# A change to a kernel

A Trainium2 kernel in Tile. Each change is traced through the code before it is run; then its result is given, and at the end why.

## The inputs

From the reference program:

~~~python
D_MODEL = 1024
BATCH = 1
SEQ = 256
DEPTH = 2
HEAD_DIM = 64
BRANCH_WIDTH = D_MODEL
N_BRANCH = 3
SSM_INNER = BRANCH_WIDTH
SSM_HEAD_DIM = 64
SSM_HEADS = SSM_INNER // SSM_HEAD_DIM
SSM_GROUPS = 4
SSM_HEADS_PER_GROUP = SSM_HEADS // SSM_GROUPS
SSM_STATE = 128
SSM_CONV_DIM = SSM_INNER + 2 * SSM_GROUPS * SSM_STATE
CONV_WIDTH = 4
SSD_CHUNK = 128
SWA_HEADS = BRANCH_WIDTH // HEAD_DIM
SWA_KV_HEADS = 4
SWA_GROUP = SWA_HEADS // SWA_KV_HEADS
SWA_WINDOW = 128
SWA_BLOCK = 128
FOX_HEADS = BRANCH_WIDTH // HEAD_DIM
FOX_BLOCK = 128
ROPE_THETA = 10000.0
NORM_EPS = 1e-6
IN_SIZES = (SSM_CONV_DIM, SSM_INNER, SSM_HEADS,
            SWA_HEADS * HEAD_DIM, SWA_KV_HEADS * HEAD_DIM, SWA_KV_HEADS * HEAD_DIM, BRANCH_WIDTH,
            FOX_HEADS * HEAD_DIM, FOX_HEADS * HEAD_DIM, FOX_HEADS * HEAD_DIM, FOX_HEADS, BRANCH_WIDTH,
            N_BRANCH * D_MODEL)
N_IN = sum(IN_SIZES)
DEPTH_2 = 1
MEM_LEN = 256
SSM_WIDTH = 512
SSM_GROUP = 16
SSM_STATE_2 = 64
def setup_inputs(seed=0):
    out = dict(first_inputs(seed))
    for name, value in second_inputs(seed + 1).items():
        if name != "x":
            out[name + "_2"] = value
    return out
def setup_inputs(seed=0):
    import zlib
    import numpy as np
    out = dict(_drawn_inputs(seed))
    spreads = {}
    factors = {'sinks': 3.731,
     'g_mem_2': 8.0,
     'lam_re_2': 64.0,
     'log_dt_2': 173.504,
     'c_im_2': 28.816,
     'g_q_2': 26.126,
     'g_k_2': 35.378,
     'g_qm_2': 6.594,
     'g_km_2': 7.961,
     'b_group_2': 52.976,
     'b_expert_2': 36.951,
     'lam_im_2': 8.0,
     'b_re_2': 8.0,
     'b_im_2': 8.0,
     'c_re_2': 8.0,
     'w_glu_2': 4.385,
     'g_ffn_2': 6.909}
    for name, (base, spread) in spreads.items():
        noise = np.random.default_rng([zlib.crc32(name.encode()), seed]).standard_normal(out[name].shape)
        drawn = base * np.exp(spread * noise) if base else spread * noise
        out[name] = __import__('jax').numpy.asarray(drawn.astype(out[name].dtype))
    for name, factor in factors.items():
        out[name] = (out[name] * factor).astype(out[name].dtype)
    return out
~~~

## The kernel

This version passes the check below. Parts that the changes do not touch are left out, as marked.

~~~python
import math
from contextlib import ExitStack, contextmanager
import numpy as np
import concourse.bass as bass
import concourse.tile as tile
from concourse import mybir
from concourse._compat import with_exitstack
import concourse._compat as _compat
def _warn_once_fixed(msg, *args, **kwargs):
    kwargs.pop("level", None)
_compat.warn_once_per_call_stack = _warn_once_fixed
_compat.log.warn_once_per_call_stack = _warn_once_fixed
# ... lines 13 to 20 left out
OP = mybir.AluOpType
AX = mybir.AxisListType
# ... lines 23 to 34 left out
OFF1 = {}
# ... lines 36 to 39 left out
    OFF1[_n] = _o
    _o += _s
def host_consts():
# ... lines 43 to 45 left out
    masks = np.zeros((3, 128, 128), np.float32)
# ... lines 47 to 98 left out
def tile_model(ctx: ExitStack, tc: tile.TileContext, I: dict, out: bass.AP):
    nc = tc.nc
    V, S, G, T = nc.vector, nc.scalar, nc.gpsimd, nc.tensor
    const = ctx.enter_context(tc.tile_pool(name="const", bufs=1))
    wp = ctx.enter_context(tc.tile_pool(name="wp", bufs=2))
    psum = ctx.enter_context(tc.tile_pool(name="psum", bufs=1, space=PS))
# ... lines 105 to 112 left out
    def wtile(shape, dt, name, bufs=2):
        return (scope[0] if name in common else scope[-1]).tile(shape, dt, name=name, bufs=bufs)
    @contextmanager
    def scoped(name):
        with tc.tile_pool(name=name, bufs=2) as p:
# ... lines 118 to 120 left out
    def mm(o, l, r, start, stop):
        T.matmul(o, l, r, start=start, stop=stop)
    x = const.tile([128, 2, 1024], F32, name="x")
    ident = const.tile([128, 128], F32, name="ident")
# ... lines 125 to 132 left out
    ident_r = const.tile([128, 128], F32R, name="ident_r")
# ... lines 134 to 139 left out
    def late_consts():
        S.copy(ident_r, ident)
        V.tensor_add(sel_r, ident[:, 0:64], ident[:, 64:128])
        S.mul(negsel_r, sel_r.bitcast(F32), -1.0)
        nc.sync.dma_start(rsign, I["c_rsign"])
        masks = wtile([128, 3, 128], F32, name="th")
        nc.sync.dma_start(masks, I["c_masks"].rearrange("m p n -> p m n"))
        S.copy(mask_r[:, 0, :], masks[:, 0, :])
        S.copy(mask_r[:, 1, :], masks[:, 1, :])
        S.copy(mask_r[:, 2, :], masks[:, 0, :])
        S.copy(mask_r[:, 3, :], masks[:, 2, :])
# ... lines 151 to 173 left out
    def wsplit(raw, n):
        scount[0] += 1
        hi, lo = (f() for f in halves[scount[0] % len(halves)])
        S.copy(hi[:, :, :n], raw[:, :, :n])
        (G if share[0] and scount[0] % share[0] == 0 else V).tensor_sub(
            lo[:, :, :n], raw[:, :, :n], hi[:, :, :n].bitcast(F32))
        return hi, lo
    def packed(ps, raw, xT):
        hi, lo = (w.rearrange("p a (b n) -> p (a b) n", b=4) for w in wsplit(raw, 512))
        for K in range(8):
            xh, xl = xT[K // 4]
            mm(ps, hi[:, K, :], xh[:, K % 4, :], K == 0, False)
            mm(ps, lo[:, K, :], xh[:, K % 4, :], False, False)
            mm(ps, hi[:, K, :], xl[:, K % 4, :], False, K == 7)
    def proj_tok(xT, src, c0, n, evict, KT=8):
        hv = wload(src, c0, n, KT)
        ps = [psum.tile([128, 512], F32, name="proj", bufs=3) for _ in range(2)]
        for i, (hi, lo) in enumerate(hv):
            for t in range(2):
                tt = slice(t * 128, t * 128 + 128)
                for j in range(2):
                    K = 2 * i + j
                    xh, xl = xT[K // 4]
                    k = K % 4
                    mm(ps[t][:, :n], xh[:, k, tt], hi[:, j, :n], K == 0, False)
                    mm(ps[t][:, :n], xh[:, k, tt], lo[:, j, :n], False, False)
                    mm(ps[t][:, :n], xl[:, k, tt], hi[:, j, :n], False, K == KT - 1)
        for t in range(2):
            evict(t, ps[t][:, :n])
    def proj_fm(xT, src, c0, n, evict, KT=8):
        for b0 in range(0, n // 128, 2):
            ps = [psum.tile([128, 512], F32, name="proj", bufs=3) for _ in range(2)]
            for k0 in range(0, KT, 4):
                hi, lo = (w.rearrange("p a (b n) -> p (a b) n", n=256)
                          for w in wpiece4(src, k0, c0 + b0 * 128))
                xh, xl = xT[k0 // 4]
                for b in range(2):
                    cs = slice(b * 128, b * 128 + 128)
                    for k in range(4):
                        mm(ps[b][:, :256], hi[:, k, cs], xh[:, k, :], k0 + k == 0, False)
                        mm(ps[b][:, :256], lo[:, k, cs], xh[:, k, :], False, False)
                        mm(ps[b][:, :256], hi[:, k, cs], xl[:, k, :], False, k0 + k == KT - 1)
            for b in range(2):
                evict(b0 + b, ps[b][:, :256])
# ... lines 218 to 221 left out
    def unit(claim=False, dt=F32):
        u = act.tile([128, 1024], dt, name="u", bufs=16)
        if claim:
            G.memset(u[:, 0:1].bitcast(F32), 0.0)
        return u
    def merged_tiles():
        return [unit(), unit()]
    def tsplit(src, t, half, scale=1.0):
        hi, lo = half
        tt = slice(t * 128, t * 128 + 128)
        ps = psum.tile([128, 4, 128], F32, name="tp", bufs=2)
        for b in range(4):
            T.transpose(ps[:, b, :], src[:, b * 128:(b + 1) * 128], ident)
        S.activation(hi[:, :, tt], ps, AF.Copy, scale=scale)
        V.scalar_tensor_tensor(lo[:, :, tt], ps, scale, hi[:, :, tt].bitcast(F32), op0=OP.mult, op1=OP.subtract)
    def rstd_of(ss, n, width, eps=EPS):
# ... lines 238 to 240 left out
        G.tensor_tensor(r2[:, :n], r[:, :n], neghalf[:, :n], op=OP.pow)
        return r2
    def norm_rows(xt, w_ap, dst):
        ss = wtile([128, 1], F32, name="ss")
        S.activation(dst, xt, AF.Square, accum_out=ss)
# ... lines 246 to 251 left out
    def normT(src, w_ap, wb=None):
        if wb is None:
            wb = load_row(w_ap, 1024)
        pair = [half_pair(), half_pair()]
        for t in range(2):
            h = unit()
# ... lines 258 to 263 left out
        S.activation(th, ps, AF.Tanh, scale=0.5)
        V.scalar_tensor_tensor(th, th, 1.0, ps, op0=OP.add, op1=OP.mult)
        V.tensor_mul(dst, dst, th)
    def run_steps(order, steps, usual):
        for step in order.split():
            step, _, k = step.partition("/")
            name, *arg = step.split(",")
# ... lines 271 to 308 stand in the diff
                               lsum[:, :nh, None].to_broadcast([128, nh, 512 // nh]), op0=OP.mult, op1=OP.mult)
    def layer(l):
        W = I["w_in"][l]
        if l == 0:
            with tc.high_priority(100000):
                xT = normT(x, None, row0)
            late_consts()
        else:
            xT = normT(x, I["norm_w"][l])
        Rs = RT = negA = cw = None
        def a_steps():
# ... lines 320 to 322 left out
            G.memset(wdf, 0.0)
# ... lines 324 to 328 left out
            for i, nme in enumerate(("dt", "cf")):
                nc.sync.dma_start(w16[:, i], W[:, OFF1[nme]:OFF1[nme] + 16].rearrange("(k p) n -> p k n", p=128))
            for c, nme, bias in rows:
                V.tensor_copy(wdv[:, :, c:c + 16], w16[:, nme == "cf"])
                nc.sync.dma_start(pb[c:c + 16, 0:1], I[bias][l].rearrange("(p o) -> p o", o=1))
# ... lines 334 to 336 left out
            S.activation(pb[:, 1:2], pb[:, 1:2], AF.Exp)
            V.tensor_mul(pb[:, 1:2], pb[:, 1:2], rsign[:, 1:2])
            dps = psum.tile([128, 512], F32, name="proj", bufs=3)
            packed(dps[:, :256], wdf, xT)
# ... lines 341 to 344 left out
            S.activation(a_, dps[:, :256], AF.Abs, bias=pb[:, 0:1])
            S.activation(a_, a_, AF.Exp, scale=-1.0)
# ... lines 347 to 357 left out
            V.tensor_tensor_scan(R, rsign[:, 2:3].to_broadcast([128, 256]), s_, 0.0, op0=OP.mult, op1=OP.add)
            Rs = wtile([128, 256], F32R, name="Rs", bufs=1)
            S.copy(Rs, R)
            V.tensor_sub(Rs[64:128], R[64:128], Rs[64:128].bitcast(F32))
            tp = psum.tile([128, 4, 128], F32, name="tp", bufs=2)
            for t in range(2):
                T.transpose(tp[:, t, :], R[:, t * 128:(t + 1) * 128], ident)
# ... lines 365 to 368 left out
        def a_conv():
# ... lines 370 to 372 left out
            V.memset(cr, 0.0)
            nc.sync.dma_start(cr[0:64], I["conv_w"][l].rearrange("j (b p) -> (j b) p", p=128))
            nc.sync.dma_start(cr[64:80], I["conv_b"][l].rearrange("(b p) -> b p", p=128))
            tp = psum.tile([128, 4, 128], F32, name="tp", bufs=2)
            T.transpose(tp[:, 0, :], cr, ident)
            V.tensor_scalar(cw, tp[:, 0, 0:80].rearrange("p (j b) -> p j b", j=5), 0.5, None, op0=OP.mult)
# ... lines 379 to 396 stand in the diff
        def c_v(c):
            vc[c] = halves2("")
            proj_tok(xT, W, OFF1["cv"] + 512 * c, 512, ev_copy(vc[c]))
        def c_att(g, t):
            if t == 0:
                yc[g] = halves2("claim")
            nS, nh = 128 * (t + 1), 4 // (t + 1)
            pv = psum.tile([128, 512], F32, name="pv", bufs=1)
            lsum = wtile([128, 8], F32, name="lsum")
# ... lines 406 to 417 stand in the diff
                j = 4 * c + b
                a = wtile([128, 256], F32, name="cva")
                S.activation(a, ps, AF.Identity, scale=cw[:, 3, j:j + 1], bias=cw[:, 4, j:j + 1])
                for d in range(1, 4):
                    V.scalar_tensor_tensor(a[:, d:], ps[:, :256 - d], cw[:, 3 - d, j:j + 1], a[:, d:],
                                           op0=OP.mult, op1=OP.add)
                th = wtile([128, 256], F32, name="cvt")
                S.activation(th, a, AF.Tanh)
                V.scalar_tensor_tensor(xs[c][:, b, :], th, 1.0, a, op0=OP.add, op1=OP.mult)
            return f
        def a_x(c):
            xs[c] = unit().rearrange("p (j s) -> p j s", j=4)
            proj_fm(xT, W, OFF1["xbc"] + 512 * c, 512, ev_xbc(c))
        def a_dt(c):
            if "ds" not in Q:
                Q["ds"] = wtile([128, 16], F32, name="dsk")
                nc.sync.dma_start(Q["ds"], bcast_rows(I["d_skip"][l], 16))
            xdt[c], ys[c] = halves2(""), halves2("")
            for t in range(2):
                tp = psum.tile([128, 4, 128], F32, name="tp", bufs=2)
                for j in range(4):
                    T.transpose(tp[:, j, :], xs[c][:, j, t * 128:t * 128 + 128], ident)
                tpv = tp.rearrange("p a (h d) -> p (a h) d", d=64)
                for dst, f in ((xdt, RT[:, t, 16 + 8 * c:24 + 8 * c]), (ys, Q["ds"][:, 8 * c:8 * c + 8])):
                    V.tensor_tensor(dst[c][:, t].rearrange("p (h d) -> p h d", h=8), tpv,
                                    f[:, :, None].to_broadcast([128, 8, 64]), op=OP.mult)
        def a_ssd(c, t):
            if t == 0:
                Q["cbt"] = []
                for g in (2 * c, 2 * c + 1):
                    ps = psum.tile([128, 512], F32, name="sc", bufs=2)
                    mm(ps[:, 0:256], xs[2][:, g, 0:128], xs[3][:, g, :], True, True)
                    mm(ps[:, 256:384], xs[2][:, g, 128:256], xs[3][:, g, 128:256], True, True)
                    cb = wtile([128, 384], F32, name="cbt")
                    S.copy(cb, ps[:, :384])
                    Q["cbt"].append(cb)
            pv = psum.tile([128, 512], F32, name="pv", bufs=1)
            nh = 4 // (t + 1)
            for h0 in range(8 * c, 8 * c + 8, nh):
                ps = psum.tile([128, 512], F32, name="sc", bufs=2)
                pw = ps.rearrange("p (h b l) -> p h b l", h=nh, b=t + 1)
                M = wtile([128, 512], F32, name="P", bufs=2)
                Mv = M.rearrange("p (h b l) -> p h b l", h=nh, b=t + 1)
                for i in range(nh):
                    h = h0 + i
                    rhs = Rs[:, None, t * 128:t * 128 + 128].to_broadcast([128, t + 1, 128])
                    mm(pw[:, i], sel_r[:, h:h + 1].to_broadcast([128, 128]), rhs, i == 0, False)
                mm(pw[:, :, t], ident_r, upper_r[:, None, :].to_broadcast([128, nh, 128]), False, True)
                for i in range(nh):
                    for b in range(t + 1):
                        S.activation(Mv[:, i, b], pw[:, i, b], AF.Exp, bias=negA[:, b, h0 + i:h0 + i + 1])
                cb = Q["cbt"][(h0 - 8 * c) // 4].rearrange("p (b l) -> p b l", b=3)
                E = G if knob[0] and (h0 // nh) % knob[0] == knob[0] - 1 else V
                if t == 0:
                    E.tensor_tensor(Mv[:, :, 0], Mv[:, :, 0], cb[:, 0:1].to_broadcast([128, nh, 128]), op=OP.mult)
                else:
                    E.tensor_tensor(Mv, Mv, cb[:, None, 1:3].to_broadcast([128, nh, 2, 128]), op=OP.mult)
                for i in range(nh):
                    hs = slice((h0 + i - 8 * c) * 64, (h0 + i - 8 * c) * 64 + 64)
                    for b in range(t + 1):
                        mm(pv[:, hs], Mv[:, i, b], xdt[c][:, b, hs], b == 0, b == t)
            V.tensor_add(ys[c][:, t], ys[c][:, t], pv)
        def post_a(c, t):
# ... lines 481 to 483 left out
            for g in range(2):
                S.activation(sq[:, g * 256:(g + 1) * 256], y[:, g * 256:(g + 1) * 256], AF.Square,
                             accum_out=ss[:, g:g + 1])
            r = rstd_of(ss, 2, 4 * 256)
            V.tensor_scalar(r[:, :2], r[:, :2], 0.5, None, op0=OP.mult)
            for g in range(2):
                gs = slice(g * 256, g * 256 + 256)
                V.scalar_tensor_tensor(y[:, gs], y[:, gs], r[:, g:g + 1],
                                       Q["nw"][:, c * 512 + g * 256:c * 512 + g * 256 + 256], op0=OP.mult, op1=OP.mult)
        def b_q(c):
            if not qb:
                qb.update({t: unit() for t in range(2)})
            proj_tok(xT, W, OFF1["bq"] + 512 * c, 512,
                     lambda t, ps: S.mul(qb[t][:, 512 * c:512 * c + 512], ps, 0.125))
        def b_kv():
            Q["kv"] = halves2("")
            proj_tok(xT, W, OFF1["bk"], 512, ev_copy(Q["kv"], S.copy))
        def rope(dst, src, t, nh):
            c = rope_t[:, t, 0, None, :].to_broadcast([128, nh, 32])
            s = rope_t[:, t, 1, None, :].to_broadcast([128, nh, 32])
# ... lines 504 to 506 left out
            E = G if knob[0] else V
            E.tensor_mul(dst[:, :, 0:32], x1, c)
            E.tensor_mul(uv, x2, s)
            E.tensor_sub(dst[:, :, 0:32], dst[:, :, 0:32], uv)
            E.tensor_mul(dst[:, :, 32:64], x2, c)
            E.tensor_mul(uv, x1, s)
# ... lines 513 to 521 stand in the diff
            tt = slice(t * 128, t * 128 + 128)
            qr = unit()
            rope(qr.rearrange("p (h d) -> p h d", h=16), qb[t].rearrange("p (h d) -> p h d", h=16), t, 16)
            kr = wtile([128, 4, 2, 64], F32, name="kr", bufs=1)
            rope(kr[:, :, 0, :], Q["kv"][:, t, 0:256].rearrange("p (h d) -> p h d", h=4), t, 4)
            V.tensor_copy(kr[:, :, 1, :], kr[:, :, 0, :])
            for c in range(2):
                tp = psum.tile([128, 4, 128], F32, name="tp", bufs=2)
                for j in range(4):
                    T.transpose(tp[:, j, :], qr[:, (4 * c + j) * 128:(4 * c + j + 1) * 128], ident)
                S.copy(Q["qT"][c][:, :, tt], tp)
# ... lines 533 to 540 stand in the diff
            sk, kT, qT = Q["sk"], Q["kT"], Q["qT"]
            nS, nh = 128 * (t + 1), 4 // (t + 1)
            pv = psum.tile([128, 512], F32, name="pv", bufs=1)
            lsum = wtile([128, 8], F32, name="lsum")
            def masks(o):
# ... lines 546 to 558 stand in the diff
            if i not in zp:
                zp[i] = [half_pair(), half_pair()]
                if i == 0:
                    Q["nw"] = load_row(I["ssm_norm_w"][l], 1024)
            y = ybr[i][c]
            proj_tok(xT, W, OFF1["abc"[i] + "z"] + 512 * c, 512, lambda t, ps: mul_silu2(y[:, t], ps))
# ... lines 565 to 568 left out
        def gate(i, c):
# ... lines 570 to 574 left out
            proj_tok(xT, W, OFF1["gates"] + 1024 * i + 512 * c, 512, ev_g)
        def pr(i, c):
            if "m" not in Q:
                Q["m"] = merged_tiles()
            cs, gt, first = slice(512 * c, 512 * c + 512), gts[i, c], ("m", c) not in Q
            E = G if knob[0] else V
            Q["m", c] = True
            def ev_p(t, ps):
                m = Q["m"][t][:, cs]
                if first:
# ... lines 585 to 589 left out
        steps = dict(dt=a_steps, cw=a_conv, ck=c_k, cq=c_q, cv=c_v, ca=c_att, ax=a_x, ad=a_dt, as_=a_ssd, bq=b_q, bk=b_kv, br=b_rope, ba=b_att,
                     z=z, g=gate, p=pr)
        run_steps(ORDER1[l], steps, SH1)
        merged = Q["m"]
# ... lines 594 to 598 left out
    def layer_out(l, pair):
        for c in range(2):
            cs = slice(512 * c, 512 * c + 512)
            proj_tok(pair, I["w_out"][l], 512 * c, 512,
                     lambda t, ps: V.tensor_add(x[:, t, cs], x[:, t, cs], ps))
    def sin_args():
        arg = unit()[:, 0:592]
# ... lines 606 to 611 left out
        V.tensor_tensor(ang.rearrange("p (t d) -> p t d", t=2), inv[:, None, :].to_broadcast([128, 2, 32]),
                        pf[:, :, None].to_broadcast([128, 2, 32]), op=OP.mult)
# ... lines 614 to 627 left out
        V.tensor_copy(rows[64:80, :].rearrange("p (a n) -> p a n", a=2), ld[64:80, :, None].to_broadcast([16, 2, 64]))
        tp = psum.tile([128, 4, 128], F32, name="tp", bufs=2)
        T.transpose(tp[:, 0, :], rows, ident)
# ... lines 631 to 646 left out
        for k, step in enumerate((1, 16)):
            G.iota(tsm[:, k], pattern=[[step, 16]], base=0, channel_multiplier=0,
                   allow_small_or_imprecise_dtypes=True)
        w = unit()
# ... lines 651 to 653 left out
        tb = tsm[:, :, None, :].to_broadcast(full)
        def times(dst, src):
            V.tensor_tensor(dst.rearrange("p (k j t) -> p k j t", k=2, j=16), tb,
                            src[:, None, :, None].to_broadcast(full), op=OP.mult)
# ... lines 658 to 665 left out
        V.tensor_scalar(av, av, TWO_PI, None, op0=OP.mult)
# ... lines 667 to 670 left out
        S.activation(cs[:, 256:848], arg, AF.Sin, scale=-1.0, bias=half_pi)
# ... lines 672 to 682 left out
        V.tensor_scalar(t3, t1, 127.0, 8388608.0, op0=OP.add, op1=OP.mult)
# ... lines 684 to 686 left out
        V.scalar_tensor_tensor(dst, t2, 1.0, t3.bitcast(F32), op0=OP.add, op1=OP.mult)
# ... lines 688 to 710 left out
    class S5:
# ... lines 712 to 748 left out
                tp = psum.tile([128, 4, 128], F32, name="tp", bufs=2)
# ... lines 750 to 755 left out
            tp = psum.tile([128, 4, 128], F32, name="tp", bufs=2)
# ... lines 757 to 781 left out
            bu = psum.tile([128, 512], F32, name="sc", bufs=2)
# ... lines 783 to 801 left out
            ps = psum.tile([128, 512], F32, name="pv", bufs=1)
# ... lines 803 to 817 left out
        def glu(self):
# ... lines 819 to 826 left out
            proj_fm([self.hp], I["w_glu_2"][0], 0, 512, ev, KT=4)
            return op_
    def rms_heads(src, nh, hd, grow, dst):
# ... lines 830 to 834 left out
        if hd == 128:
            for h in range(nh):
                S.activation(sq[:, h * hd:(h + 1) * hd], sv[:, h], AF.Square, accum_out=ss[:, h:h + 1])
# ... lines 838 to 840 left out
        else:
            S.activation(sq[:, :n], src, AF.Square)
            V.tensor_reduce(ss[:, :nh], sq[:, :n].rearrange("p (h d) -> p h d", h=nh), axis=AX.X, op=OP.add)
            rs = rstd_of(ss[:, :nh], nh, hd)
            V.tensor_tensor(dv, sv, rs[:, :nh, None].to_broadcast([128, nh, hd]), op=OP.mult)
        V.tensor_tensor(dv, dv, grow[:, None, :].to_broadcast([128, nh, hd]), op=OP.mult)
    def rope2(dst, src, cs, t, nh):
        c, s = (cs[:, k + 512 + 32 * t:k + 544 + 32 * t][:, None, :].to_broadcast([128, nh, 32]) for k in (256, 848))
# ... lines 849 to 857 left out
    def unit_row(ap):
        w = unit()
        nc.sync.dma_start(w, bcast_rows(ap, 1024))
        return w
    def mem_norm():
        mt = [unit(), unit()]
# ... lines 864 to 867 left out
        for t in range(2):
            h = unit()
# ... lines 870 to 873 left out
    def mem_kv(pair):
        kmT = unit().rearrange("p (j s) -> p j s", j=4)
        vm = unit().rearrange("p (t d) -> p t d", t=2)
        gk = load_row(I["g_km_2"][0], 128, name="gkm", bufs=1)
        def ev(t, ps):
            k = wtile([128, 512], F32, name="P")
            rms_heads(ps, 4, 128, gk, k)
            tp = psum.tile([128, 4, 128], F32, name="tp", bufs=2)
            for j in range(4):
                T.transpose(tp[:, j, :], k[:, j * 128:j * 128 + 128], ident)
            S.copy(kmT[:, :, t * 128:t * 128 + 128], tp)
        proj_tok(pair, I["w_mem_kv_2"][0], 0, 512, ev)
        proj_tok(pair, I["w_mem_kv_2"][0], 512, 512, lambda t, ps: S.copy(vm[:, t], ps))
        return kmT, vm
    def final_norm(wb):
        for t in range(2):
            h = unit()
            ss = wtile([128, 1], F32, name="ss")
            S.activation(h, x[:, t], AF.Square, accum_out=ss)
            r = rstd_of(ss, 1, 1024)
            V.scalar_tensor_tensor(x[:, t], x[:, t], r[:, 0:1], wb, op0=OP.mult, op1=OP.mult)
    def block2(pair=None):
        W = I["w_in_2"][0]
        mpair = xT = kmT = vm = u_fm = s5 = wm = wf = par = None
        def memory_norm():
            nonlocal mpair, wf
            mpair = mem_norm()
            if pair is not None:
# ... lines 902 to 911 left out
        def finish_layer():
            if pair is not None:
                layer_out(1, pair)
                final_norm(wf)
        def normed():
            nonlocal xT
            xT = normT(x, None, wm)
        def memory_kv():
            nonlocal kmT, vm
            kmT, vm = mem_kv(mpair)
        def inputs():
            nonlocal u_fm
            u_fm = unit().rearrange("p (q s) -> p q s", q=4)
            proj_fm(xT, W, OFF2["u"], 512, lambda b, ps: S.copy(u_fm[:, b, :], ps))
            s5.start(u_fm)
        gq = load_row(I["g_q_2"][0], 64, name="gq", bufs=1)
        V.tensor_scalar(gq, gq, 0.125, None, op0=OP.mult)
# ... lines 929 to 932 left out
        selm = {}
        qr, qT, iT, kT, vk = [], None, None, None, ()
        vd = wtile([128, 2, 64], F32, name="vd", bufs=1)
        wi = wtile([128, 2, 4], F32, name="wi", bufs=1)
        def ev_kv(t, ps):
# ... lines 938 to 942 left out
            S.copy(vd[:, t], ps[:, 64:128])
# ... lines 944 to 947 left out
            S.copy(kin, ps[:, 384:448])
# ... lines 949 to 951 left out
            S.mul(wi[:, t], ps[:, 448:452], 0.5)
        def ev_q(t, ps):
            qn = wtile([128, 512], F32, name="P")
            rms_heads(ps, 8, 64, gq, qn)
            rope2(qr[t][:, 0:512].rearrange("p (h d) -> p h d", h=8), qn.rearrange("p (h d) -> p h d", h=8), par[0], t, 8)
        def keys():
            nonlocal iT, kT
# ... lines 959 to 965 stand in the diff
                tp = psum.tile([128, 4, 128], F32, name="tp", bufs=2)
# ... lines 967 to 975 stand in the diff
            proj_tok(xT, W, OFF2["q"], 512, ev_q)
            for t in range(2):
                tp = psum.tile([128, 4, 128], F32, name="tp", bufs=2)
                for j in range(4):
                    T.transpose(tp[:, j, :], qr[t][:, j * 128:j * 128 + 128], ident)
                S.copy(qT[:, :, t * 128:t * 128 + 128], tp)
        def positions():
            nonlocal vk
            sb = unit(True)
# ... lines 985 to 988 left out
            kh, kl, valid, isc = (sb[:, 256 * k:256 * k + 256] for k in range(4))
# ... lines 990 to 997 left out
            V.tensor_scalar(tq[:, 1], pq, 4095, None, op0=OP.bitwise_and)
            V.tensor_copy(qf, tq)
            vk = kh, kl, valid, isc, qf
        def select(t):
            kh, kl, valid, isc, qf = vk
            V.tensor_scalar(valid, kh, qf[:, 0, t:t + 1], 8192.0, op0=OP.subtract, op1=OP.mult)
            V.tensor_add(valid, valid, kl)
            V.tensor_scalar(valid, valid, qf[:, 1, t:t + 1], None, op0=OP.is_le)
# ... lines 1006 to 1013 stand in the diff
                    h = 2 * p + a
                    if h == 0:
                        V.tensor_scalar(isc, rl[:, 0:256], wi[:, t, 0:1], None, op0=OP.mult)
                    else:
                        V.scalar_tensor_tensor(isc, rl[:, 256 * a:256 * a + 256], wi[:, t, h:h + 1], isc,
                                               op0=OP.mult, op1=OP.add)
            neg = wtile([128, 256], F32, name="cvt")
            V.tensor_scalar(neg, valid, -NEG, NEG, op0=OP.mult, op1=OP.add)
            V.tensor_mul(isc, isc, valid)
            V.tensor_add(isc, isc, neg)
            m8 = wtile([128, 8], F32, name="m8")
            for r in range(8):
                V.max(m8, isc)
                V.match_replace(isc, m8, isc, -3e38)
            V.scalar_tensor_tensor(isc, isc, -3e38, valid, op0=OP.is_equal, op1=OP.mult)
            sm = wtile([128, 256], F32R, name="selm")
            V.tensor_scalar(sm, isc, -NEG, NEG, op0=OP.mult, op1=OP.add)
            selm[t] = sm
        def dsa(t):
            if t == 0:
                R["dsa"] = half_pair()
            yd = unit()[:, 0:512]
# ... lines 1036 to 1046 stand in the diff
            R["qmT"] = qmT = unit().rearrange("p (j s) -> p j s", j=4)
            def ev_qm(t, ps):
                k = wtile([128, 512], F32, name="P")
                rms_heads(ps, 4, 128, gqm, k)
                tp = psum.tile([128, 4, 128], F32, name="tp", bufs=2)
                for j in range(4):
                    T.transpose(tp[:, j, :], k[:, j * 128:j * 128 + 128], ident)
                S.copy(qmT[:, :, t * 128:t * 128 + 128], tp)
            proj_tok(xT, W, OFF2["qm"], 512, ev_qm)
        def memory(t):
            if t == 0:
                R["mem"] = half_pair()
            qmT = R["qmT"]
            ym = unit()[:, 0:512]
            pv = psum.tile([128, 512], F32, name="pv", bufs=1)
            lsum = wtile([128, 8], F32, name="lsum")
# ... lines 1063 to 1070 stand in the diff
            R["gate", i, c] = gt = unit().rearrange("p (t d) -> p t d", t=2)
            proj_tok(xT, W, OFF2["gates"] + 1024 * i + 512 * c, 512,
                     lambda t, ps: S.activation(gt[:, t], ps, AF.Tanh, scale=0.5))
        def up(i, c):
            name, w = (("ssm", "w_up_ssm_2"), ("dsa", "w_up_dsa_2"), ("mem", "w_up_mem_2"))[i]
            gt = R["gate", i, c]
# ... lines 1077 to 1079 left out
            cs_ = slice(512 * c, 512 * c + 512)
            def ev_p(t, ps):
                if i == 2:
                    V.scalar_tensor_tensor(merged[t][:, cs_], gt[:, t], 1.0, ps, op0=OP.add, op1=OP.mult)
                else:
                    V.scalar_tensor_tensor(gt[:, t], gt[:, t], 1.0, ps, op0=OP.add, op1=OP.mult)
                    (G if i == 1 else V).tensor_add(merged[t][:, cs_], merged[t][:, cs_], gt[:, t])
# ... lines 1087 to 1089 left out
        def ahead(n):
            for _ in range(n):
# ... lines 1092 to 1103 left out
        for c in range(2):
            cs_ = slice(512 * c, 512 * c + 512)
# ... lines 1106 to 1109 left out
    kinds = dict(w=lambda: flat(wp.tile([128, 2, 512], F32, name="wraw", bufs=RAW)),
                 h=lambda: flat(wp.tile([128, 2, 512], F32, name="whi", bufs=WHI)),
                 l=lambda: flat(wp.tile([128, 2, 512], F32, name="wlo", bufs=WLO)),
                 T=lambda: flat(act.tile([128, 4, 256], F32, name="Thi", bufs=4)),
# ... lines 1114 to 1116 left out
                 b=lambda: const.tile([128, 1024], F32, name="rowb", bufs=1), u=unit)
    def ring():
        n = turns[0]
        turns[0] += 1
        if n < len(RING):
            w = kinds[RING[n]]()
            slots.append(w)
# ... lines 1124 to 1130 left out
    def fetch():
# ... lines 1132 to 1143 left out
        last.append(d)
        fetched.append(((nme, e, i), w))
# ... lines 1146 to 1151 left out
    def first_max(v, n, wts, oh, mx):
        r = v.shape[1]
        V.tensor_reduce(mx, v, axis=AX.X, op=OP.max)
        V.tensor_tensor(oh, v, mx[:, :, None].to_broadcast([128, r, n]), op=OP.is_equal)
        V.tensor_tensor(oh, oh, wts[:, None, :n].to_broadcast([128, r, n]), op=OP.mult)
        cm = wtile([128, 8], F32, name="fm_c")[:, :r]
        V.tensor_reduce(cm, oh, axis=AX.X, op=OP.max)
        V.tensor_tensor(oh, oh, cm[:, :, None].to_broadcast([128, r, n]), op=OP.is_equal)
    def runit(claim=False):
        return unit(claim, F32R)
    def router_weights():
        wr = unit()[:, 0:288].rearrange("p (k n) -> p k n", k=8)
# ... lines 1164 to 1167 left out
        V.tensor_tensor(wr, wr, g[:, :, None].to_broadcast([128, 8, 36]), op=OP.mult)
        wrs = runit()[:, 0:576].rearrange("p (k n) -> p k n", k=8)
        S.copy(wrs[:, :, 0:36], wr)
# ... lines 1171 to 1177 left out
    def moe(router):
# ... lines 1179 to 1181 left out
        S.copy(upper, upper_f)
        ones = wtile([128, 128], F32R, name="ones", bufs=1)
        V.tensor_scalar(ones, upper_f, 0.0, 1.0, op0=OP.mult, op1=OP.add)
        id2 = wtile([128, 36], F32, name="id2", bufs=1)
        V.tensor_add(id2, ident[:, 0:36], ident[:, 36:72])
# ... lines 1187 to 1191 left out
        for e in range(8):
            G.memset(wts[:, e:e + 1], float(8 - e))
# ... lines 1194 to 1199 left out
        b_ = lambda v, n: v[:, :, None].to_broadcast([128, 2, n])
        with tc.high_priority(HPR):
            for c in range(2):
                for t in range(2):
                    cs = slice(512 * c, 512 * c + 512)
# ... lines 1205 to 1220 left out
            tp = psum.tile([128, 4, 128], F32, name="tp", bufs=2)
# ... lines 1222 to 1286 left out
            tp = psum.tile([128, 4, 128], F32, name="tp", bufs=2).rearrange("p (k a) s -> p k (a s)", k=2)
# ... lines 1288 to 1296 left out
                tp = psum.tile([128, 4, 128], F32, name="tp", bufs=2)
# ... lines 1298 to 1331 left out
            tp = psum.tile([128, 4, 128], F32, name="tp", bufs=2)
# ... lines 1333 to 1339 left out
            po = [psum.tile([128, 512], F32, name="sc", bufs=2) for _ in range(2)]
# ... lines 1341 to 1353 left out
                ps = psum.tile([128, 512], F32, name="pv", bufs=1) if t == 0 else \
                    psum.tile([128, 4, 128], F32, name="tp", bufs=2).rearrange("p a s -> p (a s)")
# ... lines 1356 to 1365 left out
        firsts.extend(unit(True) for _ in range(FIRST))
# ... lines 1367 to 1398 left out
        V.tensor_reduce(om, tm, axis=AX.X, op=OP.max)
        V.tensor_scalar(om, om, float(CAP), None, op0=OP.is_gt)
# ... lines 1401 to 1416 left out
                tp = psum.tile([128, 4, 128], F32, name="tp", bufs=2)
# ... lines 1418 to 1443 left out
                    tp = psum.tile([128, 4, 128], F32, name="tp", bufs=2)
# ... lines 1445 to 1448 left out
                    po = [psum.tile([128, 512], F32, name="sc", bufs=2) for _ in range(2)]
# ... lines 1450 to 1458 left out
    def run_moe(router):
        phase.close()
        scope[:] = [ctx.enter_context(tc.tile_pool(name="moe", bufs=2))]
        extra.append(ctx.enter_context(tc.tile_pool(name="wx", bufs=1)))
# ... lines 1463 to 1493 left out
~~~

## The check

Each version is built for the chip and then run in the instruction-level simulator with its race detector on. The run must end, and the outputs must be finite and agree with the reference within bounds. A version can fail by a data race, a semaphore race, a deadlock, NaN or inf, wrong values, a read of memory that it has not written, or a refusal by the build. The simulator fills memory that was never written with NaN and refuses most reads of bytes that still belong to an earlier tile. Tile gives a tile its slot at its first write; tiles of one tag take their slots in the order in which the code first writes them, while other ready work may be reordered; a deadlock over slots is found when the kernel is built.

## Change 1, to the kernel above

~~~diff
--- before.py
+++ after.py
@@ -271,38 +271,45 @@
             knob[0] = int(k or 0)
             share[0] = int(k) if k and name not in OWN else usual
             steps[name](*(int(v) for v in arg))
-    def attn_heads(heads, scores, vsrc, pv, pcol, nS, l_out, sink=None, masks=None):
+    def attn_heads(groups, scores, vsrc, pv, pcol, nS, lsum, sink=None, masks=None):
         nb = nS // 128
-        nh = len(heads)
-        sc = psum.tile([128, 512], F32, name="sc", bufs=2)
-        scv = sc[:, :nh * nS].rearrange("p (h s) -> p h s", h=nh)
-        for i, h in enumerate(heads):
-            scores(h, scv[:, i, :], i == 0)
-        if masks is not None:
-            masks(scv)
-        nm = wtile([128, 8], F32, name="nm", bufs=4)
-        V.tensor_reduce(nm[:, :nh], scv, axis=AX.X, op=OP.max, negate=True)
-        if sink is not None:
-            ns, sk = sink
-            V.tensor_tensor(nm[:, :nh], nm[:, :nh], ns, op=OP.min)
-            V.tensor_tensor(nm[:, 4:4 + nh], nm[:, :nh], sk, op=OP.add)
-        P = wtile([128, 512], F32, name="P", bufs=2)
-        for i, h in enumerate(heads):
-            S.activation(P[:, i * nS:(i + 1) * nS], scv[:, i, :], AF.Exp, bias=nm[:, i:i + 1],
-                         accum_out=l_out[:, i:i + 1])
-        if sink is not None:
-            es = wtile([128, 4], F32, name="es", bufs=4)
-            S.activation(es[:, :nh], nm[:, 4:4 + nh], AF.Exp)
-            V.tensor_tensor(l_out, l_out, es[:, :nh], op=OP.add)
-        tp = psum.tile([128, 4, 128], F32, name="tp", bufs=2)
-        n = nh * nb
-        for j in range(n):
-            T.transpose(tp[:, j, :], P[:, j * 128:(j + 1) * 128], ident)
-        PT = wtile([128, 4, 128], F32, name="PT", bufs=2)
-        S.copy(PT[:, :n, :], tp[:, :n, :])
-        for i, h in enumerate(heads):
-            for b in range(nb):
-                mm(pv[:, pcol(h)], PT[:, i * nb + b, :], vsrc(h, b), b == 0, b == nb - 1)
+        hs = [list(range(g.start, g.stop, g.step or 1)) for g in groups]
+        nh = len(hs[0])
+        sc = [psum.tile([128, 512], F32, name="sc", bufs=2) for _ in groups]
+        scv = [v[:, :nh * nS].rearrange("p (h s) -> p h s", h=nh) for v in sc]
+        for i in range(nh):
+            for v, h in zip(scv, hs):
+                scores(h[i], v[:, i, :], i == 0)
+        for v, g, heads in zip(scv, groups, hs):
+            if masks is not None:
+                masks(v)
+            nm = wtile([128, 8], F32, name="nm", bufs=4)
+            V.tensor_reduce(nm[:, :nh], v, axis=AX.X, op=OP.max, negate=True)
+            if sink is not None:
+                ns, sk = (k[:, g] for k in sink)
+                V.tensor_tensor(nm[:, :nh], nm[:, :nh], ns, op=OP.min)
+                V.tensor_tensor(nm[:, 4:4 + nh], nm[:, :nh], sk, op=OP.add)
+            P = wtile([128, 512], F32, name="P", bufs=2)
+            for i, h in enumerate(heads):
+                S.activation(P[:, i * nS:(i + 1) * nS], v[:, i, :], AF.Exp, bias=nm[:, i:i + 1],
+                             accum_out=lsum[:, h:h + 1])
+            if sink is not None:
+                es = wtile([128, 4], F32, name="es", bufs=4)
+                S.activation(es[:, :nh], nm[:, 4:4 + nh], AF.Exp)
+                V.tensor_tensor(lsum[:, g], lsum[:, g], es[:, :nh], op=OP.add)
+            tp = psum.tile([128, 4, 128], F32, name="tp", bufs=2)
+            n = nh * nb
+            for j in range(n):
+                T.transpose(tp[:, j, :], P[:, j * 128:(j + 1) * 128], ident)
+            PT = wtile([128, 4, 128], F32, name="PT", bufs=2)
+            S.copy(PT[:, :n, :], tp[:, :n, :])
+            for i, h in enumerate(heads):
+                for b in range(nb):
+                    mm(pv[:, pcol(h)], PT[:, i * nb + b, :], vsrc(h, b), b == 0, b == nb - 1)
+    def by_halves(nh):
+        return [[slice(h0 + j, h0 + 2 * nh, 2) for j in range(2)] for h0 in range(0, 8, 2 * nh)]
+    def half_of(h):
+        return slice(64 * (h % 2), 64 * (h % 2) + 64)
     def head_norm(dst, pv, lsum, f=0.5, nh=8):
         V.reciprocal(lsum[:, :nh], lsum[:, :nh])
         V.scalar_tensor_tensor(dst.rearrange("p (h d) -> p h d", h=nh), pv.rearrange("p (h d) -> p h d", h=nh), f,
@@ -379,18 +386,11 @@
         kz, qc, vc, yc, xs, xdt, ys, qb, yb, zp, gts, Q = ({} for _ in range(12))
         def halves2(n):
             return unit(n == "claim").rearrange("p (t d) -> p t d", t=2)
-        def ev_k(c):
-            def f(b, ps):
-                S.copy(kz[c][0][0:64, b, :], ps[0:64, :])
-                V.tensor_copy(kz[c][1][64:128, b, :], ps[64:128, :])
-            return f
         def ev_copy(dst, eng=V.tensor_copy):
             return lambda t, ps: eng(dst[:, t, :], ps)
         def c_k(c):
-            kz[c] = [unit().rearrange("p (h s) -> p h s", h=4) for _ in range(2)]
-            for j in range(2):
-                G.memset(kz[c][j][64 * (1 - j):64 * (1 - j) + 64], 0.0)
-            proj_fm(xT, W, OFF1["ck"] + 512 * c, 512, ev_k(c))
+            k = kz[c] = unit().rearrange("p (h s) -> p h s", h=4)
+            proj_fm(xT, W, OFF1["ck"] + 512 * c, 512, lambda b, ps: S.copy(k[:, b, :], ps))
         def c_q(c):
             q = qc[c] = unit().rearrange("p (j s) -> p j s", j=4)
             proj_fm(xT, W, OFF1["cq"] + 512 * c, 512, lambda b, ps: S.mul(q[:, b, :], ps, 0.125))
@@ -406,12 +406,13 @@
             def masks(o):
                 mm(o[:, :, nS - 128:], ident_r, causal_r[:, None, :].to_broadcast([128, nh, 128]), False, True)
             def scores(h, o, first):
-                mm(o, qc[g][:, h // 2, t * 128:t * 128 + 128], kz[g][h % 2][:, h // 2, :nS], first, False)
+                p = half_of(h)
+                mm(o, qc[g][p, h // 2, t * 128:t * 128 + 128], kz[g][p, h // 2, :nS], first, False)
                 mm(o, negsel_r[:, 32 + 8 * g + h:33 + 8 * g + h].to_broadcast([128, 128]), Rs[:, :nS], False, False)
-            for h0 in range(0, 8, nh):
-                attn_heads(list(range(h0, h0 + nh)), scores,
+            for groups in by_halves(nh):
+                attn_heads(groups, scores,
                            lambda h, b: vc[g][:, b, h * 64:h * 64 + 64], pv,
-                           lambda h: slice(h * 64, h * 64 + 64), nS, lsum[:, h0:h0 + nh], masks=masks)
+                           lambda h: slice(h * 64, h * 64 + 64), nS, lsum, masks=masks)
             head_norm(yc[g][:, t], pv, lsum)
         def ev_xbc(c):
             def f(b, ps):
@@ -513,9 +514,8 @@
             E.tensor_add(dst[:, :, 32:64], dst[:, :, 32:64], uv)
         def b_rope(t):
             if t == 0:
-                Q["qT"], Q["kT"] = ([unit().rearrange("p (j s) -> p j s", j=4) for _ in range(2)] for _ in range(2))
-                for j in range(2):
-                    G.memset(Q["kT"][j][64 * (1 - j):64 * (1 - j) + 64], 0.0)
+                Q["qT"] = [unit().rearrange("p (j s) -> p j s", j=4) for _ in range(2)]
+                Q["kT"] = unit().rearrange("p (j s) -> p j s", j=4)
                 sk = Q["sk"] = wtile([128, 2, 16], F32, name="sk", bufs=1)
                 nc.sync.dma_start(sk[:, 0], bcast_rows(I["sinks"][l], 16))
                 V.tensor_scalar(sk[:, 1], sk[:, 0], -1.0, None, op0=OP.mult)
@@ -533,8 +533,7 @@
             tp = psum.tile([128, 4, 128], F32, name="tp", bufs=2)
             for j in range(4):
                 T.transpose(tp[:, j, :], kr[:, j].rearrange("p a d -> p (a d)"), ident)
-            S.copy(Q["kT"][0][0:64, :, tt], tp[0:64])
-            V.tensor_copy(Q["kT"][1][64:128, :, tt], tp[64:128])
+            S.copy(Q["kT"][:, :, tt], tp)
         def b_att(g, t):
             if t == 0:
                 yb[g] = halves2("claim")
@@ -546,13 +545,13 @@
                 m = causal_r if t == 0 else swa2_r.rearrange("p a b -> p (a b)")
                 mm(o, ident_r, m[:, None, :].to_broadcast([128, nh, nS]), False, True)
             def scores(h, o, first):
-                mm(o, qT[g][:, h // 2, t * 128:t * 128 + 128], kT[h % 2][:, 2 * g + h // 4, :nS], first, False)
-            for h0 in range(0, 8, nh):
-                H = slice(8 * g + h0, 8 * g + h0 + nh)
-                attn_heads(list(range(h0, h0 + nh)), scores,
+                p = half_of(h)
+                mm(o, qT[g][p, h // 2, t * 128:t * 128 + 128], kT[p, 2 * g + h // 4, :nS], first, False)
+            for groups in by_halves(nh):
+                attn_heads(groups, scores,
                            lambda h, b: Q["kv"][:, b, 256 + 64 * (2 * g + h // 4):320 + 64 * (2 * g + h // 4)],
-                           pv, lambda h: slice(h * 64, h * 64 + 64), nS, lsum[:, h0:h0 + nh],
-                           sink=(sk[:, 1, H], sk[:, 0, H]), masks=masks)
+                           pv, lambda h: slice(h * 64, h * 64 + 64), nS, lsum,
+                           sink=(sk[:, 1, 8 * g:8 * g + 8], sk[:, 0, 8 * g:8 * g + 8]), masks=masks)
             head_norm(yb[g][:, t], pv, lsum)
         ybr = (ys, yb, yc)
         def z(i, c):
@@ -959,7 +958,6 @@
             qr.extend(unit() for _ in range(2))
             iT = unit().rearrange("p (j s) -> p j s", j=4)
             kT = unit().rearrange("p (j s) -> p j s", j=4)
-            G.memset(kT, 0.0)
             proj_tok(xT, W, OFF2["k"], 452, ev_kv)
             for t in range(2):
                 tt = slice(t * 128, t * 128 + 128)
@@ -967,9 +965,7 @@
                 for j in range(4):
                     T.transpose(tp[:, j, :], qr[t][:, 512 + j * 128:640 + j * 128], ident)
                 S.copy(iT[:, 0:2, tt], tp[:, 0:2, :])
-                for j in range(2):
-                    V.tensor_copy(kT[0:64, 2 * j, tt], tp[0:64, 2 + j, :])
-                    V.tensor_copy(kT[64:128, 2 * j + 1, tt], tp[64:128, 2 + j, :])
+                V.tensor_copy(kT[:, 0:2, tt], tp[:, 2:4, :])
         def queries():
             nonlocal qT
             qT = unit().rearrange("p (j s) -> p j s", j=4)
@@ -1006,8 +1002,8 @@
             for p in range(2):
                 ps = psum.tile([128, 512], F32, name="sc", bufs=2)
                 for a in range(2):
-                    h = 2 * p + a
-                    mm(ps[:, 256 * a:256 * a + 256], iT[:, p, t * 128:t * 128 + 128], kT[:, 2 + a, :], True, True)
+                    mm(ps[:, 256 * a:256 * a + 256], iT[half_of(a), p, t * 128:t * 128 + 128], kT[half_of(a), 1, :],
+                       True, True)
                 rl = wtile([128, 512], F32, name="P")
                 S.activation(rl, ps, AF.Relu)
                 for a in range(2):
@@ -1036,11 +1032,12 @@
             pv = psum.tile([128, 512], F32, name="pv", bufs=1)
             lsum = wtile([128, 8], F32, name="lsum")
             def scores(h, o, first):
-                mm(o, qT[:, h // 2, t * 128:t * 128 + 128], kT[:, h % 2, :], True, False)
-                mm(o, ident_r, selm[t], False, True)
-            for h0 in range(0, 8, 2):
-                attn_heads([h0, h0 + 1], scores, lambda h, b: vd[:, b, :], pv,
-                           lambda h: slice(h * 64, h * 64 + 64), 256, lsum[:, h0:h0 + 2])
+                mm(o, qT[half_of(h), h // 2, t * 128:t * 128 + 128], kT[half_of(h), 0, :], first, False)
+            def masks(o):
+                mm(o, ident_r, selm[t][:, None, :].to_broadcast([128, 2, 256]), False, True)
+            for groups in by_halves(2):
+                attn_heads(groups, scores, lambda h, b: vd[:, b, :], pv,
+                           lambda h: slice(h * 64, h * 64 + 64), 256, lsum, masks=masks)
             head_norm(yd, pv, lsum, 1.0)
             tsplit(yd, t, R["dsa"])
         def mem_q():
@@ -1063,8 +1060,8 @@
             def scores(h, o, first):
                 mm(o, qmT[:, h, t * 128:t * 128 + 128], kmT[:, h, :], True, True)
             for h0 in (0, 2):
-                attn_heads([h0, h0 + 1], scores, lambda h, b: vm[:, b, h * 128:h * 128 + 128], pv,
-                           lambda h: slice(h * 128, h * 128 + 128), 256, lsum[:, h0:h0 + 2])
+                attn_heads([slice(h0, h0 + 2)], scores, lambda h, b: vm[:, b, h * 128:h * 128 + 128], pv,
+                           lambda h: slice(h * 128, h * 128 + 128), 256, lsum)
             head_norm(ym, pv, lsum, 1.0, nh=4)
             tsplit(ym, t, R["mem"])
         def gate(i, c):
~~~

### Trace

1. The hunks, in order.
- `attn_heads`: takes `groups` of slices; one `sc` PSUM tile (tag "sc", bufs=2) per group; score matmuls alternate between tiles; `lsum` indexed by head; adds `by_halves`, `half_of`.
- `c_k`: one `unit()` for `kz[c]`, no memsets, one full `S.copy`.
- `c_att`: 64-partition score operands, `by_halves(nh)`.
- `b_rope`: `Q["kT"]` one unit, memsets gone.
- `b_rope` tail: one `S.copy(Q["kT"][:, :, tt], tp)`.
- `b_att`: 64-partition operands, sinks of 8 columns sliced by `g`.
- `keys`: `G.memset(kT, 0.0)` removed; `V.tensor_copy(kT[:, 0:2, tt], tp[:, 2:4, :])`.
- `select`: operands `half_of(a)` and `kT[half_of(a), 1, :]`; output still one `ps` tile.
- `dsa`: 64-partition scores, mask moved to `masks`.
- `memory`: a single slice as group.

2. Index sets. `by_halves(4)`: h0=0, `slice(0,8,2)` = 0,2,4,6 and `slice(1,8,2)` = 1,3,5,7. `by_halves(2)`: h0=0 gives [0,2],[1,3]; h0=4 gives [4,6] and `slice(5,8,2)` = [5,7]. Each group has `nh` heads of one parity, and all 8 columns of `lsum` and of `pv` get written. In `memory`, `slice(h0, h0 + 2)` has step None, `g.step or 1` gives 1, heads 0,1 then 2,3, matching `head_norm(..., nh=4)`.

3. Slots of "sc". Can two live tiles deadlock? `bufs=2` holds both. The next call's first tile needs the slot of group 0, whose readers (`tensor_reduce`, the Exp activations) depend only on earlier matmuls and `nm`. "P", "PT" and "tp" rotate one per group, each released by that group's transposes, copy and `pv` matmuls. No cycle forms. The removed memsets take GpSimd write dependencies away, and "u" loses tiles (one per `c_k`, one in `b_rope`), so demand on its 16 slots falls.

4. Row tiles in `attn_heads`. The Trainium skill, "PSUM — Partial Sum Buffer", states that different PE row tiles may not access one PSUM bank at the same time and that software must keep them apart; two such writes of one tiling mode into one bank and quadrant raise the collision error at 4 or more fp32 columns. The Trainium skill, "TensorE: Matmul & The Clock Gate", states that the row position comes from the operands' start partition and that matmuls in distinct row groups run concurrently. Partitions 0:64 and 64:128 are thus two row tiles. Does one bank see both? In `b_att`, t=0: `scv[0]` gets heads 0,2,4,6, all `half_of` = 0:64; `scv[1]` gets 1,3,5,7, all 64:128. The two tiles are live together and each fills a 2 KiB bank, so they are different banks. `dsa` has the same split. The suspicion closes on `sc = [psum.tile(...) for _ in groups]`.

5. Mixed tile sizes in one bank. In `c_att` each 64-row matmul is followed by a full 128-row `negsel_r` matmul into the same `o`, and `masks` is also 128 rows. The measured collision is for row tiles of one tiling mode; a 128-row matmul occupies the rows of the 64-row one as well. This stays a lesser, possible risk.

6. Accumulation flags. Per bank, only `i == 0` has start. In `c_att`, t=1, nh=2, nS=256: head 0 clears bank A and writes columns 0:256; `negsel_r` adds; head 2 with start False finds clear bits at 256:512 and overwrites; the mask adds at `nS - 128:` of each. Output M is 128 columns of `qc`, so all four quadrants are cleared. The start of bank B leaves bank A alone. In `dsa`, `first` replaces `True`: head 0 starts, head 2 overwrites clear bits, then the mask of 2×256 = 512 columns adds to both. 512 fp32 fits one bank. The sums come out right.

7. Contents of the keys. `c_k`: block b of `proj_fm` holds head 2b on partitions 0:64 and 2b+1 on 64:128; `kz[g][p, h // 2, :nS]` picks that half, and `S.copy(k[:, b, :], ps)` writes all 128×256 for b=0..3. `b_rope`: `kr[:, :, 1, :]` duplicates `kr[:, :, 0, :]`, so each half of the transpose holds the KV head j. For t=1 `kT[..., :256]` needs both `b_rope` calls, as the old data columns did; the order string is left out. In `keys`, old `kT[:, 0/1]` came from `tp[:, 2]` and old `kT[:, 2/3]` from `tp[:, 3]`. New `kT[:, 0]` = `tp[:, 2]` is read by `dsa`, new `kT[:, 1]` = `tp[:, 3]` by `select`. Indices 2 and 3 are never written and never read now, so the removed memset leaves no unwritten read.

8. Sinks and strided operands. `sk[:, 1, 8g:8g+8][:, g]` with step 2 yields nh columns in head order, matching `nm[:, :nh]`. `lsum[:, g]` is a stride-2 fp32 SBUF pattern along the partition's row, starting at partition 0 like `es`. `accum_out=lsum[:, h:h + 1]` is written by the Exp before the add reads it. `nm[:, 4:4 + nh]` with nh ≤ 4 fits 8 columns.

9. `select`. One tile per p: `ps = psum.tile([128, 512], F32, name="sc", bufs=2)`, 2048 bytes per partition, one bank. Trip p=0, a=0: operands `iT[0:64, 0, ...]`, `kT[0:64, 1, :]`, row tile 0, output columns 0:256, partitions 0:128. Trip a=1: operands at 64:128, row tile 64, output columns 256:512 of the same bank, same four quadrants. Does anything separate them? They are adjacent on TensorE. Their columns are disjoint, so no data dependency exists, and Tile gives two TensorE instructions queue order only, which does not cover different row tiles. Both inputs were ready since `keys`. Matmuls start in order, but distinct row groups overlap in time. Before the change both used 128 rows and ran one after the other. Now two row tiles write one bank and quadrant unordered, 256 columns each. p=1 repeats it, for both t. `h = 2 * p + a` is still set in the later loop, so its removal is harmless.

10. Weighing. Steps 2, 3, 4, 6, 7 and 8 close; values would be right if the writes were serialised, since each `select` matmul has its own start and nothing accumulates. Step 5 is possible and would come earlier, with the same kind of failure. Step 9 is present on every schedule, at the first `select` call with p=0: two row-tile writes into one PSUM bank with no ordering. A refusal at build is conceivable, but no printed line shows one. The forecast is a PSUM bank conflict reported as a data race.

Verdict before the run: it fails with a data race (chance of passing: 10 in 100).

### Result

The version failed with a data race.

~~~text
PsumBankConflict: PSUM bank conflict (core 0): PE WRITE(sc_9855) and the earlier PE WRITE(sc_9855) both use PSUM bank 7, partitions 0-31, and nothing orders them: the earlier instruction is PE instruction #5426 and engine PE is only synchronized with PE instructions through #5419. PSUM collision: two Tensor Engine matmuls from different row tiles (stationary operands at SBUF partitions 0 and 64, tiling mode 64x128) write the same PSUM bank quadrant (partitions 0-127 and 0-127) without ordering. The PE array runs different row tiles of one tiling mode concurrently; on trn2 this is NRT error 1004 (PSUM_COLLISION) at 4 or more fp32 columns per matmul and silently wrong sums at 1-2 columns.
Prior Instruction I-9856 :  PE Matmult wait:S[DVE_49]>=1045 out=[dt.float32@sc_9855_set:[[512, 128], [1, 256]]] in=[dt.float32@u_9548_set+256:[[1024, 64], [1, 256]], dt.float32@u_9547_set:[[1024, 64], [1, 128]]] start_tensor_calc=True stop_tensor_calc=True tile_size=(64, 128) tile_position=(0, 0) 
Current Instruction I-9857 :  PE Matmult out=[dt.float32@sc_9855_set+256:[[512, 128], [1, 256]]] in=[dt.float32@u_9548_set+65792:[[1024, 64], [1, 256]], dt.float32@u_9547_set+65536:[[1024, 64], [1, 128]]] start_tensor_calc=True stop_tensor_calc=True tile_size=(64, 128) tile_position=(64, 0) 
~~~

## Trying a fix

Step 9 found it: I-9856, tile_position (0, 0), and I-9857, (64, 0), are the `a` = 0 and 1 matmuls of `select`, both writing `sc_9855` in bank 7. The repair must give each row tile its own bank; `dsa`, `c_att` and `b_att` already do.

~~~diff
--- before.py
+++ after.py
@@ -1001,10 +1001,11 @@
             V.tensor_scalar(valid, valid, qf[:, 1, t:t + 1], None, op0=OP.is_le)
             for p in range(2):
-                ps = psum.tile([128, 512], F32, name="sc", bufs=2)
+                ps = [psum.tile([128, 512], F32, name="sc", bufs=2) for _ in range(2)]
                 for a in range(2):
-                    mm(ps[:, 256 * a:256 * a + 256], iT[half_of(a), p, t * 128:t * 128 + 128], kT[half_of(a), 1, :],
+                    mm(ps[a][:, :256], iT[half_of(a), p, t * 128:t * 128 + 128], kT[half_of(a), 1, :],
                        True, True)
                 rl = wtile([128, 512], F32, name="P")
-                S.activation(rl, ps, AF.Relu)
+                for a in range(2):
+                    S.activation(rl[:, 256 * a:256 * a + 256], ps[a][:, :256], AF.Relu)
                 for a in range(2):
                     h = 2 * p + a
~~~

Two live "sc" tiles never share a bank, so the row tiles at 0 and 64 are apart. At p=1 each slot is reused only after its Relu, which itself waited for the matmul. Both slots of `bufs=2` can now be in use at once, but each Relu needs only its own matmul and, for `rl`, a "P" slot that earlier tiles free, so no cycle arises. `rl` keeps its layout and the head sum its order. The remaining risk is a hidden fault in `dsa`, whose 64-row scores meet a 128-row mask. Chance of passing: 87 in 100.

The patched version passed the check.

The pass confirms that separate `sc` tiles end the conflict in `select`, and that the feared fault in `dsa` does not show; the patched version was not run on a chip. This is a cure: each bank that `select` writes receives one row tile at a time, and no order is added between the two matmuls. Separate banks were not the only possible repair, as the try's "must" suggests: an order between the two writes would meet the rule too. It gives up the shared tile: each call of `select` takes four half-filled `sc` tiles and four Relu activations. The printed code shows no other place to mend.

## Why change 1 failed

The rule comes from the Trainium skill, "PSUM — Partial Sum Buffer": different row tiles must not access one bank at the same time, and two of one tiling mode that write one bank and quadrant raise error 1004 at 4 or more fp32 columns. Before the change this matmul took all 128 partitions against the zero-padded `kT[:, 2 + a, :]`. With 256 columns per matmul, a chip would by that page be harmed too (not run).

The trace in hindsight. Step 9 decided it, with step 4 holding for the shared helper. Step 6's sentence that per bank only `i == 0` has start is false for `memory`: its `scores` passes `True, True` for both heads of one `sc` tile. That does no harm, because the two heads write different columns and nothing accumulates onto them. The result settles step 10's doubt about a refusal at build: the kernel built and ran.

It also answers step 5 for the checker: the patched version leaves `c_att`'s 64-row and 128-row matmuls in one bank, and no conflict is reported; the chip is not run. Step 7 rested on left-out lines: the order string for `b_rope`, and the lines of `ev_kv` that must fill both halves of the key columns.

Step 9's "first `select` call with p=0" is borne out as to p: the 128-column operand of I-9856 starts at offset 0 of its tile, which is p=0 and t=0. That this is the first call is only likely, since the lines that call `select` are left out.

To carry over. When a change replaces zero-padded 128-partition matmul operands by slices 0:64 and 64:128, list for every PSUM tile which row tiles write it, at every call site and not only in the shared helper. A loop over halves that writes different columns of one 2 KiB tile puts two row tiles in one bank, which is a fault where they write the same quadrants and nothing orders the writes.
